# A change to a kernel

A Trainium2 kernel in raw Bass. Each change is traced through the code before it is run; then its result is given, and at the end why.

## The inputs

From the reference program:

~~~python
D_MODEL = 1024
BATCH = 1
SEQ = 1024
DEPTH = 1
DEC_BATCH = 8
DEC_SEQ = 4
PAST_LEN = 4096
PAGE_SIZE = 128
EPS = 1e-6
M_HEADS = 4
M_HD = 128
M_DIM = M_HEADS * M_HD
M_CONV = 4
M_CHUNK = 64
N_HEADS = 8
N_KV = 2
N_HPG = N_HEADS // N_KV
N_HD = 64
N_DIM = N_HEADS * N_HD
CMP_BLK = 32
SEL_BLK = 64
TOPK = 16
WINDOW = 512
SEL_QBLK = 64
WIN_QBLK = 128
FORCE_SCORE = 1e4
NB = 32
MAX_DIST = 1024
MEM_LEN = 256
X_HEADS = 4
X_HD = D_MODEL // X_HEADS
D_FF = 2816
F_CONV = 3
IN_SIZES = (M_DIM, M_DIM, M_HEADS, M_HEADS, M_DIM, N_DIM, 2 * N_KV * N_HD, 2 * N_KV * N_HD, 2 * N_KV * N_HD, 3 * N_HEADS, D_MODEL, D_MODEL)
IN_DIM = 3 * M_DIM + 2 * M_HEADS + N_DIM + 6 * N_KV * N_HD + 3 * N_HEADS + 2 * D_MODEL
kernel_name = 'hybrid_mlstm_nsa_decoder_step'
~~~

The reference program's inputs, by name, type and shape:

~~~text
x_prompt: float32 [1, 1024, 1024]
x_sample: float32 [8, 4, 1024]
mem_prompt: float32 [1, 256, 1024]
cache_nsa_kv: float32 [1, 320, 128, 4, 2, 64]
cache_win_kv: float32 [1, 8, 512, 2, 2, 64]
state_mlstm_C: float32 [1, 8, 4, 128, 128]
state_mlstm_n: float32 [1, 8, 4, 128]
state_mlstm_m: float32 [1, 8, 4]
state_mlstm_conv: float32 [1, 8, 3, 512]
state_ffn_conv: float32 [1, 8, 2, 2816]
cache_mem_kv: float32 [1, 8, 256, 2, 4, 256]
page_table: int32 [8, 32]
rel_bias: float32 [32, 8]
norms: float32 [1, 6, 1024]
w_in: float32 [1, 1024, 4896]
m_gate_b: float32 [1, 2, 4]
m_conv_w: float32 [1, 4, 512]
m_conv_b: float32 [1, 512]
m_wq: float32 [1, 4, 128, 128]
m_wk: float32 [1, 4, 128, 128]
m_norm: float32 [1, 4, 128]
cmp_w1: float32 [1, 2, 2048, 64]
cmp_w2: float32 [1, 2, 64, 64]
cmp_pe: float32 [1, 2, 32, 64]
w_up_m: float32 [1, 512, 1024]
w_up_n: float32 [1, 512, 1024]
w_out: float32 [1, 1024, 1024]
x_wq: float32 [1, 1024, 1024]
x_wkv: float32 [1, 1024, 2048]
x_wo: float32 [1, 1024, 1024]
f_wu: float32 [1, 1024, 2816]
f_wg: float32 [1, 1024, 2816]
f_wd: float32 [1, 2816, 1024]
f_conv_w: float32 [1, 3, 2816]
f_conv_b: float32 [1, 2816]
~~~

## The kernel

This version passes the check below. Parts that the changes do not touch are left out, as marked.

~~~python
from contextlib import ExitStack, contextmanager
import concourse.bass as bass
import numpy as np
from concourse import mybir
F32 = mybir.dt.float32
I32 = mybir.dt.int32
F32R = mybir.dt.float32r
ACT = mybir.ActivationFunctionType
ALU = mybir.AluOpType
AX = mybir.AxisListType
ds = bass.ds
P = 128
D = 1024
KD = D // P
TP = 1024
NTILE = TP // P
NSEQ, TS = 8, 4
NS = NSEQ * TS
T = TP + NS
# ... lines 20 to 22 left out
MH, MD = 4, 128
NH, HD = 8, 64
NPAIR = NH // 2
CB = 32
SB = 64
TOPK = 16
WIN = 512
PAST, PAGE = 4096, 128
NPAGE = PAST // PAGE
NBUCKET, MAX_DIST = 32, 1024
MEM = 256
# ... lines 34 to 37 left out
CMP_SCALE = float(HD) ** -0.5
C_V, C_OG = 0, 516
# ... lines 40 to 42 left out
NFEAT = 12
# ... lines 44 to 56 left out
        ins = nc.tensor.matmul(out, w[a], x[b], start=first and n == 0, stop=last and n == 2)
# ... lines 58 to 61 left out
    def link(self, ins):
        self.n += 1
        ins.then_inc(self.sem, 1)
        self.eng.wait_ge(self.sem, self.base + self.n)
# ... lines 66 to 77 left out
def clear_runs(nc, used):
    numbers = sorted(s.num for s in used)
    first = [n for n in numbers if n - 1 not in numbers]
    last = [n for n in numbers if n + 1 not in numbers]
# ... lines 82 to 100 left out
def front(nc, A, K, consts, gains, pages, x, high, low, wlow, extra, ring, tokm, tokn, zm, zn, zhalf, hm, cw, gb, sm, psum):
# ... lines 102 to 115 left out
    with stage(nc, "front") as (ctx, sem):
# ... lines 117 to 125 left out
        S = {m: sem(m) for m in names}
# ... lines 127 to 243 left out
        def _(act):
# ... lines 245 to 282 left out
            for k in range(KD):
# ... lines 284 to 287 left out
                nc.scalar.activation(high[:, k, :], x[:, k, :], ACT.Copy, scale=gains[:, 0, k:k + 1]).then_inc(S["x_high"], 1)
# ... lines 289 to 292 left out
            nc.scalar.activation(rstd[:, 0:NTILE], rstd[:, 0:NTILE], ACT.Sqrt).then_inc(S["root_ready"], 1)
            nc.scalar.activation(rstd[0:NS, NTILE:n], rstd[0:NS, NTILE:n], ACT.Sqrt).then_inc(S["root_ready"], 1)
# ... lines 295 to 319 left out
            for j in range(2, nchunk):
# ... lines 321 to 327 left out
                if 7 <= j < 7 + MH:
                    act.wait_ge(S["conv_ready"], j - 6)
                    nc.scalar.activation(hm[:, j - 7, 0:TP], hm[:, j - 7, 0:TP], ACT.Silu).then_inc(S["silu_done"], 1)
# ... lines 331 to 336 left out
        def _(ve):
# ... lines 338 to 346 left out
            def drain_chunk(j):
                ve.wait_ge(S["chunk_ready"], j + 1)
                dst = (zm[:, j, :] if j < 4 else zn[:, j - 4, :]).rearrange("p (g t) -> p g t", g=NG)
                scale = CMP_SCALE if 4 <= j < 4 + NPAIR else 1.0
# ... lines 351 to 365 left out
            ve.wait_ge(S["root_ready"], 2)
            nc.vector.reciprocal(rstd[:, 0:NTILE], rstd[:, 0:NTILE])
            nc.vector.reciprocal(rstd[0:NS, NTILE:n], rstd[0:NS, NTILE:n]).then_inc(S["rstd_ready"], 1)
# ... lines 369 to 391 left out
            def convolve(c):
                ve.wait_ge(S["chunk_drained"], c + 1)
                conv.link(nc.vector.tensor_scalar(hm[:, c, 0:TP], zm[:, c, 0:TP], cw[:, c, 3:4], cw[:, c, 4:5], ALU.mult, ALU.add))
                for k in range(3):
                    d = 3 - k
                    ins = nc.vector.scalar_tensor_tensor(out=hm[:, c, d:TP], in0=zm[:, c, 0:TP - d], scalar=cw[:, c, k:k + 1],
# ... lines 398 to 413 left out
def mlstm(nc, A, O, K, N, zm, zn, hm, cw, wqk, tokm, tokn, sm, pages, psum):
    lf, b, a = sm["lf"], sm["b"], sm["a"]
    n = NTILE + 1
    R = NTILE * MH
    with stage(nc, "mlstm") as (ctx, sem):
        sb = lambda n, s: ctx.enter_context(nc.sbuf_tensor(n, s, F32))
        qT, kt = sb("qT", [P, MH, TP]), sb("kt", [P, NTILE, MH, MD])
        assert nc.sbuf_base == N["kv_at"] + 4 * NPAGE * 2 * PAGE
        kT = sb("kT", [P, MH, TP])
        xs, ys = sb("xs", [P, 4, NSEQ, 3 + TS]), sb("ys", [P, 4, NSEQ, TS])
        mnorm = sb("mnorm", [P, MH, MD])
        dec, kw = sb("dec", [P, 2, MH, P]), sb("kw", [P, 2, MH, MD])
        C, Ct = sb("C", [P, MH, MD + 1]), sb("Ct", [P, MH, P])
# ... lines 427 to 430 left out
        den, ss, r2, fac = sb("den", [P, R]), sb("ss", [P, R]), sb("r2", [P, R]), sb("fac", [P, R])
        sq = sb("sqs", [P, MH, MD])
        assert nc.sbuf_base <= W1_AT
        names = ("loaded", "conv_kept", "staged", "conv_steps", "conv_ready", "silu_done", "steps", "cum_ready",
                 "og_scaled", "ones_set", "q_ready", "k_ready", "q_copied", "k_copied", "kt_ready", "kt_copied",
# ... lines 436 to 442 stand in the diff
        wide = lambda bank: psum[:, bank:bank + 2, :].rearrange("p b (h t) -> p (b h) t", h=2)[:, :, 0:MD + 1]
        row4 = lambda bank: psum[:, bank, :].rearrange("p (h t) -> p h t", h=MH)
        per_all = lambda v: v.unsqueeze(1).to_broadcast([P, MH, P])
        va = lambda i, h: tokm[:, i, C_V + h * (MD + 1):C_V + (h + 1) * (MD + 1)]
# ... lines 447 to 454 stand in the diff
        num = kT
        def first_page(eng, e, g, done):
            eng.dma_start(N["kv"][:, e, :], A["pool"][ds(g, 1), :, 0:2 * PAGE].rearrange("a p x -> (a p) x")).then_inc(done, 16)
# ... lines 458 to 464 left out
        def pages_over_queries(eng, some, done):
            page = page_numbers(nc, eng, pages, some[0], len(some), N["n_pool"])
            eng.wait_ge(S["inter_ready"], NTILE)
# ... lines 468 to 470 left out
        def _(sp):
            sp.dma_start(xs[:, :, :, 0:3], A["m_state"]).then_inc(S["loaded"], 16)
            sp.dma_start(mnorm[:, :, :], A["m_norm"].partition_broadcast(P)).then_inc(S["loaded"], 16)
            sp.dma_start(O["p_mconv"], zm[:, :, TP - 3:TP]).then_inc(S["conv_kept"], 16)
# ... lines 475 to 479 left out
            sp.dma_start(O["zkv"], zn[:, 4:8, :]).then_inc(S["stored"], 16)
            sp.dma_start(O["tkv"], tokn[:, :, 0:2 * P]).then_inc(S["stored"], 16)
# ... lines 482 to 488 stand in the diff
            sp.wait_ge(S["stored"], 112)
        @block.gpsimd
        def _(pool):
            ones = tokm[:, 0:NTILE, C_V:C_V + MH * (MD + 1)].rearrange("p t (h v) -> p t h v", h=MH)[:, :, :, MD]
            nc.gpsimd.memset(ones, 1.0).then_inc(S["ones_set"], 1)
            pool.wait_ge(S["loaded"], 32)
# ... lines 495 to 501 left out
            def scale_output_gate(t):
                x = tokm[:, t, C_OG:C_OG + 512]
                nc.gpsimd.tensor_tensor(x, x, mnorm[:, :, :].rearrange("p h v -> p (h v)"), ALU.mult).then_inc(S["og_scaled"], 1)
            def gate(i):
                pool.wait_ge(S["og_scaled"], i + 1)
                pool.wait_ge(S["ss_ready"], i + 1)
                nc.gpsimd.tensor_tensor(chunk(num, i), chunk(num, i), tokm[:, i, C_OG:C_OG + 512].rearrange("p (h v) -> p h v", h=MH), ALU.mult
                                        ).then_inc(S["gated"], 1)
            def scale(i):
                nc.gpsimd.tensor_tensor(chunk(num, i), chunk(num, i), chunks(fac[:, :])[:, i, :].unsqueeze(2).to_broadcast([P, MH, MD]), ALU.mult
                                        ).then_inc(S["scaled_pool"], 1)
            weigh_keys(0)
            for i in range(1, NTILE):
                weigh_keys(i)
                scale_output_gate(i - 1)
                if i >= 3:
                    gate(i - 3)
            scale_output_gate(NTILE - 1)
            gate(NTILE - 3)
            gate(NTILE - 2)
            pool.wait_ge(S["factors_ready"], 1)
# ... lines 523 to 530 stand in the diff
                for j, (ready, copied) in enumerate((("q_ready", "q_copied"), ("k_ready", "k_copied"))):
                    if h:
                        pe.wait_ge(S[copied], h)
                    for c in range(2):
                        last = nc.tensor.matmul(psum[:, 2 * j + c, :], wqk[:, j, h, :], hm[:, h, c * 512:(c + 1) * 512], start=True, stop=True)
# ... lines 536 to 561 left out
            def update(i):
                pe.wait_ge(S["kw_ready"], i + 1)
                if i:
                    pe.wait_ge(S["C_ready"], i + 1)
                for h in range(MH):
                    last = nc.tensor.matmul(wide(2)[:, h, :], kw[:, i % 2, h, :], va(i, h), start=True, stop=True)
                last.then_inc(S["update_ready"], 1)
            def from_state(i):
                pe.wait_ge(S["C_ready"], i + 1)
                if i:
                    pe.wait_ge(S["num_ready"], i)
                for h in range(MH):
                    last = nc.tensor.matmul(wide(4)[:, h, :], qT[:, h, i * P:(i + 1) * P], C[:, h, :], start=True, stop=True)
                last.then_inc(S["inter_ready"], 1)
            def from_chunk(i):
# ... lines 577 to 579 left out
                else:
                    pe.wait_ge(S["intra_copied"], 2 * i)
# ... lines 582 to 601 left out
            nc.tensor.matmul(psum[:, GATE, 320:320 + R], K["last"][:, :], m1[:, :], start=True, stop=True)
            nc.tensor.matmul(psum[:, GATE, 320 + R:320 + 2 * R], K["last"][:, :], b[:, 0:NTILE, :].rearrange("p t h -> p (t h)"),
                             start=True, stop=True).then_inc(S["last_ready"], 1)
# ... lines 605 to 612 left out
            for i in range(NTILE):
                from_chunk(i)
                update(i)
                if i + 2 < NTILE:
                    spread_maxima(i + 2)
# ... lines 618 to 623 stand in the diff
            last.then_inc(S["C_turned"], 1)
            pe.wait_ge(S["intra_copied"], 2 * NTILE)
# ... lines 626 to 633 stand in the diff
                    last = nc.tensor.transpose(psum[:, out_bank(n), h * P:(h + 1) * P], num[:, h, i * P:(i + 1) * P], K["ident"][:, :])
                last.then_inc(S["turned"], 1)
        @block.scalar
        def _(act):
            def queries_keys(h):
                act.wait_ge(S["q_ready"], h + 1)
                nc.scalar.activation(qT[:, h, :].rearrange("p (c t) -> p c t", c=2), psum[:, 0:2, :], ACT.Copy).then_inc(S["q_copied"], 1)
                act.wait_ge(S["k_ready"], h + 1)
                nc.scalar.activation(kT[:, h, :].rearrange("p (c t) -> p c t", c=2), psum[:, 2:4, :], ACT.Copy, scale=MD ** -0.5
# ... lines 643 to 653 left out
            def copy_numerators(i):
                act.wait_ge(S["intra_ready"], i + 1)
                nc.scalar.activation(chunk(num, i), wide(6)[:, :, 0:MD], ACT.Copy).then_inc(S["intra_copied"], 1)
                nc.scalar.activation(den[:, MH * i:MH * (i + 1)], wide(6)[:, :, MD], ACT.Copy).then_inc(S["intra_copied"], 1)
            def squares(i):
# ... lines 659 to 661 left out
                for h in range(MH):
                    r = MH * i + h
                    ins = nc.scalar.activation(sq[:, h, :], num[:, h, i * P:(i + 1) * P], ACT.Square, accum_out=ss[:, r:r + 1])
                ins.then_inc(S["ss_ready"], 1)
# ... lines 666 to 671 stand in the diff
                nc.scalar.activation(chunk(hm, i), row4(out_bank(n)), ACT.Copy).then_inc(S["h_stored"], 1)
            queries_keys(0)
# ... lines 674 to 681 left out
            nc.scalar.activation(hm[:, :, TP:T], hm[:, :, TP:T], ACT.Silu).then_inc(S["silu_done"], 1)
# ... lines 683 to 687 left out
            for i in range(NTILE):
                copy_numerators(i)
                if i + 2 < NTILE:
# ... lines 691 to 701 stand in the diff
            ch, conv, run, tail = (Chain(ve, S[k]) for k in ("steps", "conv_steps", "run_steps", "tail"))
            def convolve_sample():
                for c in range(4):
                    nc.vector.tensor_copy(xs[:, c, :, 3:3 + TS], zm[:, c, TP:T].rearrange("p (b t) -> p b t", t=TS)).then_inc(S["staged"], 1)
                ve.wait_ge(S["staged"], 4)
                ve.wait_ge(S["loaded"], 32)
# ... lines 708 to 710 left out
                for k in range(3):
                    for c in range(4):
                        ins = nc.vector.scalar_tensor_tensor(out=ys[:, c, :, :], in0=xs[:, c, :, k:k + TS], scalar=cw[:, c, k:k + 1],
                                                             in1=ys[:, c, :, :], op0=ALU.mult, op1=ALU.add)
                    conv.link(ins)
                nc.vector.tensor_copy(hm[:, :, TP:T].rearrange("p c (b t) -> p c b t", t=TS), ys[:, :, :, :]).then_inc(S["conv_ready"], 1)
            def decays(i):
# ... lines 718 to 720 left out
                nc.vector.tensor_tensor(dec[:, i % 2, :, :], per_all(K["causal_t"][:, :]), row4(0), ALU.subtract).then_inc(S["dec_ready"], 1)
            def weigh_scores(i):
                ve.wait_ge(S["exp_done"], i + 1)
                ve.wait_ge(S["score_ready"], i + 1)
                nc.vector.tensor_tensor(dec[:, i % 2, :, :], dec[:, i % 2, :, :], row4(1), ALU.mult).then_inc(S["weighted"], 1)
            def next_state(i):
                ve.wait_ge(S["update_ready"], i + 1)
                ve.wait_ge(S["inter_ready"], i + 1)
                for h in range(MH):
                    r = MH * i + h
                    ins = nc.vector.scalar_tensor_tensor(out=C[:, h, :], in0=C[:, h, :], scalar=ex[:, SL, r:r + 1], in1=wide(2)[:, h, :],
# ... lines 732 to 734 left out
            def numerators(i):
                ve.wait_ge(S["intra_copied"], 2 * (i + 1))
                for h in range(MH):
# ... lines 738 to 740 left out
                    ins = nc.vector.scalar_tensor_tensor(out=x, in0=wide(4)[:, h, 0:MD], scalar=ex[:, SC, r:r + 1], in1=x, op0=ALU.mult, op1=ALU.add)
# ... lines 742 to 773 left out
            nc.vector.tensor_tensor(ex[:, SL, :], before, ML[:, :], ALU.subtract).then_inc(S["ex_ready"], 1)
            decays(0)
# ... lines 776 to 786 stand in the diff
                nc.vector.tensor_scalar(fac[:, r], fac[:, r], 1.0 / MD, EPS, ALU.mult, ALU.add).then_inc(S["square_ready"], 1)
            def row_factors(n, r):
                ve.wait_ge(S["root_ready"], n + 1)
                tail.link(nc.vector.reciprocal(fac[:, r], fac[:, r]))
                nc.vector.tensor_tensor(fac[:, r], fac[:, r], r2[:, r], ALU.mult).then_inc(S["factors_ready"], 1)
                ve.wait_ge(S["factors_ready"], n + 1)
            def scale(i):
                ve.wait_ge(S["gated"], i + 1)
                nc.vector.tensor_tensor(chunk(num, i), chunk(num, i), chunks(fac[:, :])[:, i, :].unsqueeze(2).to_broadcast([P, MH, MD]), ALU.mult
                                        ).then_inc(S["scaled"], 1)
            for i in range(LATE):
                weigh_scores(i + 1)
                if i + 2 < NTILE:
# ... lines 800 to 819 stand in the diff
BIASW = TP + P
NCMP = TP // CB
STRIPW, CSTRIPW, WSTRIPW = TP, NCMP + 4 * (NTILE - 1), WIN + P
def first_layer(nc, w1, psum, bank, at, width, kv, rows):
    for j in range(CB // 2):
        for g in range(2):
            last = nc.tensor.matmul(psum[g * HD:(g + 1) * HD, bank, at:at + width], w1[:, kv, j, :], rows(g, j),
# ... lines 827 to 833 left out
def states_and_blocks(nc, A, O, K, N, zn, hm, tokm, sm, pages, ring, tile_at, spare, psum):
# ... lines 835 to 837 left out
    with stage(nc, "sab") as (ctx, sem):
# ... lines 839 to 845 left out
        kv_in = [N["kv"], sb("kv1", [P, NPAGE, 2 * PAGE])]
# ... lines 847 to 858 left out
        wqk, mnorm = heads_weights(ring), dead("mnorm", [NS, MH, MD])
# ... lines 860 to 864 left out
        qT, kT = sb("qT", [P, MH, NS]), sb("kT", [P, MH, NS])
        kwm = dead("kwm", [NS, 2, MH * MD])
        dec, tmp = dead("dec", [NS, MH, NS]), dead("tmp", [NS, MH, NS])
        num, sq = sb("num", [NS, MH, MD]), sb("sq", [NS, MH, MD])
# ... lines 869 to 871 left out
        sc, wl, sl, emt, r1, r2, nq = (sb(n, [NS, MH]) for n in ("sc", "wl", "sl", "emt", "r1", "r2", "nq"))
# ... lines 873 to 879 left out
        S = {n: sem(n) for n in names}
        loaded = [sem(f"loaded{b}") for b in range(2)]
        loaded_soft = [N["soft"][f"c{b}"] for b in range(2)]
        block = ctx.enter_context(nc.Block())
        last = NTILE
        a, b = sm["a"][0:NS, last, :], sm["b"][0:NS, last, :]
        ones, ident = K["ones"], K["ident"]
        heads = lambda x: x.rearrange("p (h t) -> p h t", h=MH)
        wide = psum[0:NS, 6:8, :].rearrange("p b (h t) -> p (b h) t", h=2)[:, :, 0:MD + 1]
        va = tokm[0:NS, last, C_V:C_V + MH * (MD + 1)].rearrange("p (h v) -> p h v", h=MH)
        per_head = lambda v, n: v.unsqueeze(2).to_broadcast([NS, MH, n])
        per_all = lambda v: v.unsqueeze(1).to_broadcast([NS, MH, NS])
        SP_N, POOL_N, ACT_N = 12, 12, 8
# ... lines 893 to 895 left out
        def load(eng, n, first, count, done):
            page = page_numbers(nc, eng, pages, n * NPAGE + first, count, N["n_pool"])
            if n >= 2:
                eng.wait_ge(S["layer1_ready"], 2 * (n - 1))
            for e, g in zip(range(first, first + count), page):
                eng.dma_start(kv_in[n % 2][:, e, :], A["pool"][ds(g, 1), :, 0:2 * PAGE].rearrange("a p x -> (a p) x")
                              ).then_inc(done[n % 2], 16)
        def pages_before(n, part):
            return sum(part(m) for m in range(1, n + 1) if m % 2 == n % 2)
        def turn_pairs(copy, kv):
            for g in range(2):
                for odd in range(2):
                    copy(pairs[odd * HD:(odd + 1) * HD, kv, g, 0:NPR],
                         zn[g * HD:(g + 1) * HD, Q_KCMP - 4 + kv, odd:TP:2]).then_inc(S["turned_pairs"], 1)
# ... lines 910 to 939 left out
        def _(pe):
# ... lines 941 to 973 left out
            def first(n, kv):
                if kv == 0 and n == 0:
                    pe.wait_ge(N["w1_ahead"], 16)
                    pe.wait_ge(N["kv_ahead"], 16 * NPAGE)
# ... lines 978 to 985 stand in the diff
                elif n:
                    pe.wait_ge(S["act_ready"], 2 * (n - 1) + kv + 1)
                c = lambda g, j: slice((2 * kv + g) * PAGE // 2 + j * PAGE // CB, (2 * kv + g) * PAGE // 2 + (j + 1) * PAGE // CB)
                first_layer(nc, w1, psum, layer1_bank(n, kv), 0, NB, kv, lambda g, j: kv_in[n % 2][:, :, c(g, j)]).then_inc(S["layer1_ready"], 1)
            def second(n):
                pe.wait_ge(S["act_ready"], 2 * n + 2)
                if n:
                    pe.wait_ge(S["copied"], n + 1)
                else:
                    pe.wait_ge(S["copied"], 1)
                nc.tensor.matmul(psum[:, 2, 0:NB], w2[:, 0, :], act_out[:, n % 2, 0, :], start=True, stop=True)
                nc.tensor.matmul(psum[:, 2, P:2 * P], act_out[:, n % 2, 1, :], w2[:, 1, :], start=True, stop=True
                                 ).then_inc(S["layer2_ready"], 1)
# ... lines 999 to 1006 left out
            def from_state(heads):
                pe.wait_ge(N["C_ahead"], 16)
                for h in heads:
                    for q in range(NSEQ):
                        c = slice(h * NS + q * TS, h * NS + (q + 1) * TS)
                        mm = nc.tensor.matmul(psum[:, 7, c], C[:, q, h, :], qT[:, h, q * TS:(q + 1) * TS], start=True, stop=True)
                mm.then_inc(S["inter_ready"], 1)
# ... lines 1014 to 1031 left out
            def update(q):
                pe.wait_ge(S["masked_ready"], q + 1)
                if q == 0:
                    pe.wait_ge(S["num_read"], 1)
                if q >= 2:
                    pe.wait_ge(S["updated"], q - 1)
                for h in range(MH):
                    mm = nc.tensor.matmul(psum[:, 6 + q % 2, h * MD:(h + 1) * MD], kwm[:, q % 2, h * MD:(h + 1) * MD], va[:, h, 0:MD],
                                          start=True, stop=True)
                mm.then_inc(S["update_ready"], 1)
            def turn_out():
                pe.wait_ge(S["gated_ready"], 1)
                for h in range(MH):
                    mm = nc.tensor.transpose(psum[:, 5, h * NS:(h + 1) * NS], num[:, h, :], ident[0:NS, 0:NS])
                mm.then_inc(S["turned"], 1)
            queries_keys()
            first(0, 0)
            first(0, 1)
# ... lines 1050 to 1054 left out
            last_entries()
            first(1, 0)
            bias_part(0)
# ... lines 1058 to 1084 stand in the diff
            def bias_part(q):
                act.wait_ge(S["vec_ready"], q + 1)
                nc.scalar.activation(onehot[0:NH, q * BP:(q + 1) * BP], psum[0:NH, 2, 0:BP], ACT.Copy).then_inc(S["vec_copied"], 1)
            def gelu(n, kv):
                act.wait_ge(S["layer1_ready"], 2 * n + kv + 1)
                if n >= 2:
                    act.wait_ge(S["layer2_ready"], n - 1)
                nc.scalar.activation(act_out[:, n % 2, kv, :], psum[:, layer1_bank(n, kv), 0:NB], ACT.Gelu_apprx_tanh, bias=pb[:, kv:kv + 1]
                                     ).then_inc(S["act_ready"], 1)
            for g in range(2):
                act.dma_start(pairs[:, :, g, NPR:], A["cmp_pe"]).then_inc(S["pe_loaded"], 16)
            act.dma_start(mnorm[:, :, :], A["m_norm"].partition_broadcast(NS)).then_inc(S["small_loaded"], 16)
# ... lines 1097 to 1100 left out
            act.wait_ge(S["qk_ready"], 1)
            k = MD ** -0.5
# ... lines 1103 to 1116 stand in the diff
                nc.scalar.activation(dec[:, h, :], dec[:, h, :], ACT.Exp, bias=sm["a"][0:NS, last, h:h + 1]).then_inc(S["exps_ready"], 1)
            act.wait_ge(S["differences_ready"], 1)
            for v in (sc, emt, wl, sl):
# ... lines 1120 to 1136 stand in the diff
            def signal(ins, name):
                ins.then_inc(S[name], 1)
                ve.wait_ge(S[name], 1)
            def blocks(n):
                ve.wait_ge(S["layer2_ready"], n + 1)
                nc.vector.tensor_copy(N["kc"][:, n, :], psum[:, 2, 0:NB])
                nc.vector.tensor_copy(N["vc"][:, n, :], psum[:, 2, P:2 * P]).then_inc(S["copied"], 1)
# ... lines 1144 to 1148 left out
            def update(q):
                ve.wait_ge(S["update_ready"], q + 1)
                if q + 2 < NSEQ:
                    mask(q + 2)
                ch.link(nc.vector.tensor_tensor(C[:, q, :, :], C[:, q, :, :], slb[:, q, :].unsqueeze(2).to_broadcast([P, MH, MD]), ALU.mult))
                nc.vector.tensor_tensor(C[:, q, :, :], C[:, q, :, :], heads(psum[:, 6 + q % 2, :]), ALU.add).then_inc(S["updated"], 1)
            nc.vector.memset(va[:, :, MD], 1.0)
            nc.vector.tensor_tensor(tmp[:, :, :], per_all(ident[0:NS, 0:NS]), per_head(a, NS), ALU.mult).then_inc(S["diag_a_ready"], 1)
# ... lines 1157 to 1179 left out
            signal(nc.vector.tensor_tensor(sl[:, :], m0[:, :], ML[:, 0:MH], ALU.subtract), "differences_ready")
# ... lines 1181 to 1184 left out
            nc.vector.tensor_tensor(dec[:, :, :], dec[:, :, :], heads(psum[0:NS, 3, 2 * P:3 * P]), ALU.mult)
            signal(nc.vector.tensor_tensor(kw[:, :, :], kw[:, :, :], per_head(wl[:, :], MD), ALU.mult), "weighted_ready")
            signal(nc.vector.tensor_tensor(slrow[:, :, :], K["slast8"][0:NS, 0:NSEQ].unsqueeze(2).to_broadcast([NS, NSEQ, MH]),
                                           sl[:, :].unsqueeze(1).to_broadcast([NS, NSEQ, MH]), ALU.mult), "scale_ready")
            mask(0)
            mask(1)
            ve.wait_ge(S["own2_ready"], 1)
# ... lines 1192 to 1200 stand in the diff
            ch.link(nc.vector.scalar_tensor_tensor(out=r2[:, :], in0=nq[:, :], scalar=-1.0, in1=nq[:, :], op0=ALU.mult, op1=ALU.max))
            ch.link(nc.vector.tensor_tensor(r2[:, :], r2[:, :], emt[:, :], ALU.max))
            ch.link(nc.vector.reciprocal(r2[:, :], r2[:, :]))
            ch.link(nc.vector.tensor_tensor(num[:, :, :], num[:, :, :], per_head(r2[:, :], MD), ALU.mult))
            ch.link(nc.vector.tensor_tensor(sq[:, :, :], num[:, :, :], num[:, :, :], ALU.mult))
            ch.link(nc.vector.tensor_reduce(r1[:, :], sq[:, :, :], AX.X, ALU.add))
            signal(nc.vector.tensor_scalar(r1[:, :], r1[:, :], 1.0 / MD, EPS, ALU.mult, ALU.add), "square_ready")
            ve.wait_ge(S["scale_spread"], 1)
            ch.link(nc.vector.tensor_copy(slb[:, :, :], psum[:, 3, 0:NSEQ * MH].rearrange("p (b h) -> p b h", h=MH)))
# ... lines 1210 to 1229 stand in the diff
    src = A["bias_vec"][h:h + 1, 0:STRIPW]
    return bass.AP(tensor=src.tensor, offset=src.offset, ap=[[1, P], [1, STRIPW]])
def backwards(x):
    last = list(x.ap[-1])
# ... lines 1234 to 1245 left out
    after = dict(zip(gaps, own))
# ... lines 1247 to 1255 left out
def sparse_attention(nc, A, O, K, N, zn, hm, tokn, gates, pages, on, ring, tile_at, hm_at, cmp_at, psum):
    items = sparse_items()
    at = {x: u for u, x in enumerate(items)}
    U = len(items)
    NBUF = 3
    FIRST, REST = slice(0, 2), slice(2, None)
    CH = 4 * PAGE
    LASTC = CHUNKS - 1
    NBLK = PAST // SB
    CMPK, WINK, NK = CHUNKS, CHUNKS + 1, CHUNKS + 2
# ... lines 1266 to 1268 left out
    def keys(u):
        br, p, t = items[u]
        first = 0 if br == SEL else max(0, t - WIN // P)
# ... lines 1272 to 1294 left out
    scaled = [u for u in range(U) if items[u][0] in (CMP, SEL, SLIDE)]
# ... lines 1296 to 1302 left out
    with stage(nc, "nsa") as (ctx, sem):
# ... lines 1304 to 1314 left out
        kv = (tile_at("na_kv0", [P, 4, 2 * CH], hm_at), kv1)
# ... lines 1316 to 1328 left out
        wt, fac, least, tot = sb("wt", [P, 2, NK]), sb("fac", [P, 2, NK]), sb("least", [P, 2]), sb("tot", [P, 2])
# ... lines 1330 to 1334 left out
        S = {n: sem(n) for n in names}
# ... lines 1336 to 1352 left out
        def load(eng, m, mine, done):
            _, s, c = chunk(m)
            page = [g for b in range(mine[0][0], mine[-1][0] + 1)
                    for g in page_numbers(nc, eng, pages, (4 * s + b) * NPAGE + 4 * c, 4, N["n_pool"])]
            slot_free(eng, m)
            for (b, p), g in zip(mine, page):
                eng.dma_start(kv[m % 2][:, b, 2 * PAGE * p:2 * PAGE * (p + 1)],
                              A["pool"][ds(g, 1), :, 2 * PAGE:4 * PAGE].rearrange("a p x -> (a p) x")).then_inc(done[m % 2], 16)
        @block.sync
        def _(sp):
# ... lines 1363 to 1377 left out
            sp.dma_start(A["hm_spill"], hm).then_inc(S["hm_kept"], 16)
            load_chunk(0)
            load_strip(1)
            for u in range(U):
# ... lines 1382 to 1390 left out
                if br == PAGES:
# ... lines 1392 to 1394 left out
                    elif m % 2 == 0:
                        slot_free(sp, m)
                        sp.dma_start(hm, A["hm_spill"]).then_inc(S["hm_back"], 16)
# ... lines 1398 to 1655 left out
        def _(ve):
# ... lines 1657 to 1700 left out
            def page_logits(u):
# ... lines 1702 to 1707 left out
                blocks = lambda t: t.rearrange("p (b t) -> p b t", t=SB)
# ... lines 1709 to 1880 left out
def merge(nc, A, h, high, low, hm, on, x_half, gated, dst_high, dst_low, over, ring, acc):
# ... lines 1882 to 1884 left out
    with stage(nc, "merge") as (ctx, sem):
# ... lines 1886 to 1888 left out
        sg = ctx.enter_context(nc.sbuf_tensor("mg_gate", [P, T], F32))
# ... lines 1890 to 1893 left out
        S = {n: sem(n) for n in names}
# ... lines 1895 to 1990 left out
        def _(ve):
# ... lines 1992 to 2003 left out
            for u, (r, i) in enumerate(units):
# ... lines 2005 to 2008 left out
                gate = gated[:, i, :] if r == 0 else sg[:, :]
# ... lines 2010 to 2019 left out
def out_and_query(nc, A, K, gains, high, low, y, x, x_low, qx, half, mem, mem_halves, key_high, key_low, ring, psum):
# ... lines 2021 to 2029 left out
    with stage(nc, "oq") as (ctx, sem):
# ... lines 2031 to 2039 left out
        S = {m: sem(m) for m in names}
# ... lines 2041 to 2236 left out
        def _(ve):
# ... lines 2238 to 2264 left out
            def scale(g):
                ve.wait_ge(S["spread_ready"], g + 1)
                ve.wait_ge(S["y_copied"], NG * 4 + 4 * (g + 1))
                r = psum[:, SUM[0], 64:64 + GW].unsqueeze(1).to_broadcast([P, 4, GW])
                for c in (slice(0, 4), slice(4, 8)):
                    nc.vector.tensor_tensor(y[:, c, col(g)], y[:, c, col(g)], r, ALU.mult).then_inc(S["scaled"], 1)
# ... lines 2271 to 2356 left out
        S = {n: sem(n) for n in names}
# ... lines 2358 to 2426 left out
def cross(nc, A, O, K, qx, mk, mv, kv, qz, vo, ox, ring, psum):
    units = [(i, h) for i in range(NTILE) for h in range(XH)]
    U = len(units)
    DC = KD // XH
    NRING, NPB = 4, 3
    KEYS_AT, VALUES_AT, OUT_AT = (4, 12), (20, 28), (23, U - 1)
    with stage(nc, "x") as (ctx, sem):
# ... lines 2434 to 2436 left out
        sp_, spt = sb("sp", [P, MEM]), sb("spt", [P, 2, P])
# ... lines 2438 to 2441 left out
        S = {n: sem(n) for n in names}
        loaded = [sem(f"loaded{j}") for j in range(NRING)]
# ... lines 2444 to 2575 left out
        def _(ve):
# ... lines 2577 to 2580 left out
            def scale(u):
                s = sums[:, u % NPB:u % NPB + 1]
                ve.wait_ge(S["exp_ready"], u + 1)
                nc.vector.reciprocal(s, s).then_inc(S["inverted"], 1)
                ve.wait_ge(S["inverted"], u + 1)
                nc.vector.tensor_scalar(p[:, u % NPB, :], p[:, u % NPB, :], s, None, ALU.mult).then_inc(S["probs_ready"], 1)
# ... lines 2587 to 2632 left out
def feed_forward(nc, A, O, K, gains, ox, high, low, x, y, mid, mid_low, small, extra, spare, ring, tile_at, psum):
# ... lines 2634 to 2658 left out
    with stage(nc, "ff") as (ctx, sem):
# ... lines 2660 to 2688 left out
        S = {m: sem(m) for m in names}
# ... lines 2690 to 2827 left out
        def _(act):
# ... lines 2829 to 2872 left out
            def gelu(i, g):
                act.wait_ge(S["conv_ready"], count[(UP(i), g)])
                c = cv_of(i)[:, col(g)]
                nc.scalar.activation(c, c, ACT.Gelu_apprx_tanh).then_inc(S["gelu_ready"], 1)
# ... lines 2877 to 2998 left out
        def _(ve):
# ... lines 3000 to 3029 left out
            def scale(g):
                ve.wait_ge(S["spread_ready"], g + 1)
                ve.wait_ge(S["y_copied"], NG * 4 + 4 * (g + 1))
                r = psum[:, SUM, 64:64 + GW].unsqueeze(1).to_broadcast([P, 4, GW])
                for c in (slice(0, 4), slice(4, 8)):
                    nc.vector.tensor_tensor(y[:, c, col(g)], y[:, c, col(g)], r, ALU.mult).then_inc(S["scaled"], 1)
# ... lines 3036 to 3051 left out
            def convolve(i, g):
# ... lines 3053 to 3068 left out
                for k in (1, 0):
                    d = 2 - k
                    f = max(a, d)
                    ins = nc.vector.scalar_tensor_tensor(out=cv[:, f:b], in0=u[:, f - d:b - d], scalar=taps[:, i, k:k + 1],
# ... lines 3073 to 3086 left out
            def gate(i, g):
                v = (GATE(i), g)
                wait_step(ve, *v)
                ve.wait_ge(S["factored"], count[v])
                if i < 2:
                    ve.wait_ge(x_stored[g], 16)
                nc.vector.tensor_tensor(mid[:, i, col(g)], bank(v), cv_of(i)[:, col(g)], ALU.mult).then_inc(S["mid_stored"], 1)
# ... lines 3094 to 3105 left out
            def drain(u, g):
# ... lines 3107 to 3111 left out
                else:
                    ins = nc.vector.tensor_tensor(z[:, f, col(g)], z[:, f, col(g)], bank(v), ALU.add)
# ... lines 3114 to 3250 left out
def build(nc, A, O):
    with ExitStack() as ctx:
# ... lines 3253 to 3259 left out
        psum = ctx.enter_context(nc.psum_tensor("psum", [P, 8, 512], F32))
# ... lines 3261 to 3267 left out
        hm, zm = low[:, 0:4, :], low[:, 4:8, :]
        x = low
        late = ctx.enter_context(ExitStack())
        zn = sb("zn", [P, NFEAT - 4, T], late)
# ... lines 3272 to 3274 left out
        tokm = sb("tokm", [P, NTILE + 1, C_OG + 512], early)
# ... lines 3276 to 3283 left out
        with ExitStack() as c:
            N = {"n_pool": A["pool"].shape[0],
                 "soft": {n: ctx.enter_context(nc.semaphore(n)) for n in ("c0", "c1", "n0", "n1")}}
            N.update({n: ctx.enter_context(nc.semaphore(n)) for n in ("w1_ahead", "C_ahead", "kv_ahead")})
# ... lines 3288 to 3291 left out
            N.update(block_views(tile_at("blocks", [P, BLOCKS_W], place["tokm"])))
# ... lines 3293 to 3319 left out
        with ExitStack() as c:
            mk, mv = sb("mk", [P, KD, MEM], c), sb("mv", [P, 2, D], c)
            kv = tile_at("x_kv", [P, 4, KD * MEM], high_at)
# ... lines 3323 to 3364 left out
def lay_out(v):
# ... lines 3366 to 3412 left out
    blocks = PAST + qd[:, None] - (np.arange(P) * CB + CB - 1)[None, :]
# ... lines 3414 to 3449 left out
def kernel(**inputs):
# ... lines 3451 to 3461 left out
    R = {n: r["out_" + n] for n in OUTS}
# ... lines 3463 to 3480 left out
~~~

## The check

Each version is built for the chip and then run in the instruction-level simulator with its race detector on. The run must end, and the outputs must be finite and agree with the reference within bounds. A version can fail by a data race, a semaphore race, a deadlock, NaN or inf, wrong values, a read of memory that it has not written, or a refusal by the build. The simulator fills memory that was never written with NaN and refuses most reads of bytes that still belong to an earlier tile.

## Change 1, to the kernel above

~~~diff
--- before.py
+++ after.py
@@ -436,7 +436,7 @@
                  "rows_ready", "run_steps", "m1_ready", "m1_copied", "last_ready", "carried", "mct_ready", "mrows_ready",
                  "ex_ready", "weights_ready", "mb_ready", "dec_ready", "exp_done", "score_ready", "weighted", "kw_ready", "update_ready",
                  "inter_ready", "intra_ready", "C_ready", "num_ready", "ss_ready", "tail", "square_ready", "root_ready",
-                 "intra_copied", "gated", "factors_ready", "scaled", "scaled_pool", "turned", "h_stored", "C_turned", "finished",
+                 "intra_copied", "gated", "factors_ready", "scaled", "scaled_pool", "scaled_act", "state_copied", "turned", "h_stored", "C_turned", "finished",
                  "stored")
         S = {n: sem(n) for n in names}
         block = ctx.enter_context(nc.Block())
@@ -447,8 +447,8 @@
         chunks = lambda v: v.rearrange("p (i h) -> p i h", h=MH)
         SC, EMT, WL, SL = range(4)
         GATE, LASTS, ROWS = 7, 7, 7
-        POOL_SCALES, VE_SCALES, LATE = (0, 1, 2, 3), (4, 5, 6), NTILE - 1
-        OUT_ORDER = (0, 4, 1, 5, 2, 6, 3, 7)
+        POOL_SCALES, ACT_SCALES, VE_SCALES, LATE = (0, 1, 2), (3,), (4, 5, 7, 6), NTILE - 1
+        OUT_ORDER = (0, 3, 1, 4, 2, 5, 7, 6)
         out_bank = lambda n: (0, 1, 6, 7)[n % 4]
         chunk = lambda x, i: x[:, :, i * P:(i + 1) * P]
         EARLY_ROWS, LATE_ROWS = slice(0, MH * LATE), slice(MH * LATE, R)
@@ -482,7 +482,8 @@
             sp.dma_start(O["winp"], A["winp"]).then_inc(S["stored"], 16)
             pages_over_keys(sp, N["kv_ahead"])
             pages_over_queries(sp, range(0, NPAGE // 2), N["kv_ahead"])
-            sp.wait_ge(S["finished"], 2)
+            sp.wait_ge(S["finished"], 1)
+            sp.wait_ge(S["state_copied"], 1)
             sp.dma_start(O["p_C"], Ct[:, :, :]).then_inc(S["stored"], 16)
             sp.dma_start(O["p_n"], cn[:, :]).then_inc(S["stored"], 16)
             sp.dma_start(O["p_m"], mc[0:1, NTILE, :]).then_inc(S["stored"], 16)
@@ -523,8 +524,6 @@
             for i in POOL_SCALES:
                 pool.wait_ge(S["gated"], i + 1)
                 scale(i)
-                if i == 2:
-                    gate(NTILE - 1)
         @block.tensor
         def _(pe):
             def project_head(h):
@@ -618,6 +617,8 @@
                 from_state(i)
                 if i + 2 < NTILE:
                     scores(i + 2)
+            for _ in range(3):
+                nc.tensor.matmul(psum[:, 0, :], zn[:, 0, 0:P], zn[:, 0, 0:512], start=True, stop=True)
             pe.wait_ge(S["C_ready"], NTILE + 1)
             for h in range(MH):
                 last = nc.tensor.transpose(psum[:, 2, h * P:(h + 1) * P], C[:, h, 0:MD], K["ident"][:, :])
@@ -626,8 +627,10 @@
             for n, i in enumerate(OUT_ORDER):
                 if i in POOL_SCALES:
                     pe.wait_ge(S["scaled_pool"], i + 1)
+                elif i in ACT_SCALES:
+                    pe.wait_ge(S["scaled_act"], 1)
                 else:
-                    pe.wait_ge(S["scaled"], i - VE_SCALES[0] + 1)
+                    pe.wait_ge(S["scaled"], VE_SCALES.index(i) + 1)
                 if n >= 4:
                     pe.wait_ge(S["h_stored"], n - 3)
                 for h in range(MH):
@@ -666,6 +669,14 @@
             def root(n, r):
                 act.wait_ge(S["square_ready"], n + 1)
                 nc.scalar.activation(fac[:, r], fac[:, r], ACT.Sqrt).then_inc(S["root_ready"], 1)
+            def scale(i):
+                act.wait_ge(S["factors_ready"], 1)
+                act.wait_ge(S["gated"], i + 1)
+                for h in range(MH):
+                    r = MH * i + h
+                    x = num[:, h, i * P:(i + 1) * P]
+                    ins = nc.scalar.activation(x, x, ACT.Copy, scale=fac[:, r:r + 1])
+                ins.then_inc(S["scaled_act"], 1)
             def store_turned(n):
                 i = OUT_ORDER[n]
                 act.wait_ge(S["turned"], n + 1)
@@ -691,11 +702,13 @@
                     exponents(i + 2)
                 if i == LATE:
                     root(0, EARLY_ROWS)
+                    for j in ACT_SCALES:
+                        scale(j)
                 squares(i)
-            store_turned(0)
-            store_turned(1)
+            act.wait_ge(S["C_turned"], 1)
+            nc.scalar.activation(Ct[:, :, :], row4(2), ACT.Copy).then_inc(S["state_copied"], 1)
             root(1, LATE_ROWS)
-            for n in range(2, NTILE):
+            for n in range(NTILE):
                 store_turned(n)
         @block.vector
         def _(ve):
@@ -776,11 +789,12 @@
             weigh_scores(0)
             decays(1)
             ve.wait_ge(S["weights_ready"], 1)
-            def row_squares(i, r):
+            def row_divisors(i, r):
                 ve.wait_ge(S["num_ready"], i + 1)
                 tail.link(nc.vector.scalar_tensor_tensor(out=r2[:, r], in0=den[:, r], scalar=-1.0, in1=den[:, r], op0=ALU.mult, op1=ALU.max))
                 tail.link(nc.vector.tensor_tensor(r2[:, r], r2[:, r], ex[:, EMT, r], ALU.max))
                 tail.link(nc.vector.reciprocal(r2[:, r], r2[:, r]))
+            def row_squares(i, r):
                 ve.wait_ge(S["ss_ready"], i + 1)
                 tail.link(nc.vector.tensor_tensor(fac[:, r], ss[:, r], r2[:, r], ALU.mult))
                 tail.link(nc.vector.tensor_tensor(fac[:, r], fac[:, r], r2[:, r], ALU.mult))
@@ -800,20 +814,28 @@
                     decays(i + 2)
                 next_state(i)
                 numerators(i)
+            def scale_late():
+                ve.wait_ge(S["og_scaled"], NTILE)
+                for h in range(MH):
+                    r = MH * LATE + h
+                    x = num[:, h, LATE * P:(LATE + 1) * P]
+                    ins = nc.vector.scalar_tensor_tensor(out=x, in0=x, scalar=fac[:, r:r + 1], in1=tokm[:, LATE, C_OG + h * MD:C_OG + (h + 1) * MD],
+                                                         op0=ALU.mult, op1=ALU.mult)
+                ins.then_inc(S["scaled"], 1)
+            row_divisors(LATE - 1, EARLY_ROWS)
             row_squares(LATE - 1, EARLY_ROWS)
             next_state(LATE)
             row_factors(0, EARLY_ROWS)
             numerators(LATE)
             fin = Chain(ve, S["finished"])
             fin.link(nc.vector.tensor_copy(cn[:, :], C[:, :, MD]))
+            row_divisors(LATE, LATE_ROWS)
             scale(VE_SCALES[0])
             row_squares(LATE, LATE_ROWS)
             scale(VE_SCALES[1])
             row_factors(1, LATE_ROWS)
-            ve.wait_ge(S["C_turned"], 1)
-            fin.link(nc.vector.tensor_copy(Ct[:, :, :], row4(2)))
-            scale(VE_SCALES[2])
-            scale(LATE)
+            scale_late()
+            scale(VE_SCALES[3])
             ve.wait_ge(S["h_stored"], NTILE)
             fin.link(nc.vector.memset(sq[:, 0, 0:1], 0.0))
 BRANCHES = CMP, SEL, SLIDE = range(3)
@@ -978,8 +1000,9 @@
                 elif kv == 0:
                     pe.wait_ge(loaded[n % 2], 16 * pages_before(n, hard))
                     pe.wait_ge(loaded_soft[n % 2], 16 * pages_before(n, soft))
-                if n == 1:
+                if n == 1 and kv == 0:
                     pe.wait_ge(S["qk_copied"], 3)
+                elif n == 1:
                     pe.wait_ge(S["q_read"], 1)
                 elif n == 2:
                     pe.wait_ge(S["act_ready"], kv + 1)
@@ -1058,27 +1081,41 @@
             first(1, 1)
             bias_part(1)
             from_state((0, 1))
+            first(2, 0)
             bias_part(2)
-            from_state((2, 3))
+            first(2, 1)
             bias_part(3)
-            first(2, 0)
             own_second()
             second(0)
-            first(2, 1)
+            second(1)
+            first(3, 0)
+            second(2)
+            first(3, 1)
+            from_state((2, 3))
+            first(4, 0)
             turn_inter()
-            second(1)
+            second(3)
             from_step()
+            first(4, 1)
             spread_scales()
-            for n in range(3, NSEQ):
-                first(n, 0)
-                second(n - 1)
-                if n < 7:
-                    update(2 * (n - 3))
-                if n == 5:
-                    turn_out()
-                first(n, 1)
-                if n < 7:
-                    update(2 * (n - 3) + 1)
+            update(0)
+            update(1)
+            first(5, 0)
+            second(4)
+            update(2)
+            first(5, 1)
+            update(3)
+            update(4)
+            turn_out()
+            first(6, 0)
+            second(5)
+            update(5)
+            first(6, 1)
+            update(6)
+            update(7)
+            first(7, 0)
+            second(6)
+            first(7, 1)
             second(NSEQ - 1)
         @block.scalar
         def _(act):
@@ -1103,14 +1140,17 @@
             nc.scalar.activation(qT[:, :, :], heads(psum[:, 3, 0:P]), ACT.Copy).then_inc(S["qk_copied"], 1)
             nc.scalar.activation(kT[:, :, :], heads(psum[:, 3, P:2 * P]), ACT.Copy, scale=k).then_inc(S["qk_copied"], 1)
             nc.scalar.activation(kw[:, :, :], heads(psum[0:NS, 4, :]), ACT.Copy, scale=k).then_inc(S["qk_copied"], 1)
+            load(act, 2, SP_N, ACT_N, loaded)
             act.wait_ge(S["bias_ready"], 1)
             for kv in range(2):
                 nc.scalar.activation(act_own[:, kv, :], psum[:, kv, OWN_AT:OWN_AT + NCMP], ACT.Gelu_apprx_tanh, bias=pb[:, kv:kv + 1]
                                      ).then_inc(S["own_act"], 1)
             gelu(0, 0)
             gelu(0, 1)
-            load(act, 2, SP_N, ACT_N, loaded)
             bias_part(0)
+            gelu(1, 0)
+            gelu(1, 1)
+            load(act, 3, SP_N, ACT_N, loaded)
             bias_part(1)
             act.wait_ge(S["exponents_ready"], 1)
             for h in range(MH):
@@ -1120,17 +1160,17 @@
                 nc.scalar.activation(v[:, :], v[:, :], ACT.Exp).then_inc(S["exps_ready"], 1)
             bias_part(2)
             bias_part(3)
-            for n in range(1, NSEQ):
+            for n in range(2, NSEQ):
                 gelu(n, 0)
-                if n == 1:
+                gelu(n, 1)
+                if n + 2 < NSEQ:
+                    load(act, n + 2, SP_N, ACT_N, loaded)
+                if n == 3:
                     act.wait_ge(S["inter_ready"], 2)
                     nc.scalar.activation(inter[:, :, :], heads(psum[:, 7, 0:P]), ACT.Copy).then_inc(S["inter_copied"], 1)
-                gelu(n, 1)
-                if n == 2:
+                if n == 4:
                     act.wait_ge(S["square_ready"], 1)
                     nc.scalar.activation(r1[:, :], r1[:, :], ACT.Sqrt).then_inc(S["root_ready"], 1)
-                if n + 2 < NSEQ:
-                    load(act, n + 2, SP_N, ACT_N, loaded)
         @block.vector
         def _(ve):
             ch = Chain(ve, S["steps"])
@@ -1192,9 +1232,11 @@
             nc.vector.tensor_copy(N["kcmp"], psum[:, 2, 0:NCMP])
             nc.vector.tensor_copy(N["vcmp"], psum[:, 2, P:2 * P]).then_inc(S["copied"], 1)
             blocks(0)
+            blocks(1)
+            blocks(2)
             ve.wait_ge(S["inter_turned"], 1)
             ch.link(nc.vector.tensor_tensor(num[:, :, :], heads(psum[0:NS, 5, :]), per_head(sc[:, :], MD), ALU.mult))
-            blocks(1)
+            blocks(3)
             ve.wait_ge(S["intra_ready"], 1)
             ch.link(nc.vector.tensor_tensor(num[:, :, :], num[:, :, :], wide[:, :, 0:MD], ALU.add))
             signal(nc.vector.tensor_tensor(nq[:, :], nq[:, :], wide[:, :, MD], ALU.add), "num_read")
@@ -1210,20 +1252,23 @@
             ch.link(nc.vector.tensor_copy(sl8[:, :], psum[0:NSEQ, 3, 64:64 + 2 * MH]))
             ch.link(nc.vector.tensor_tensor(n8[:, :, :], n8[:, :, :], sl8[:, 0:MH].unsqueeze(2).to_broadcast([NSEQ, MH, MD]), ALU.mult))
             signal(nc.vector.tensor_tensor(n8[:, :, :], n8[:, :, :], heads(psum[0:NSEQ, 4, :]), ALU.add), "norm_ready")
-            ve.wait_ge(S["inter_ready"], 2)
-            for n in range(2, 6):
-                blocks(n)
-                update(2 * n - 4)
-                if n == 2:
-                    ve.wait_ge(S["root_ready"], 1)
-                    ch.link(nc.vector.reciprocal(r1[:, :], r1[:, :]))
-                    ch.link(nc.vector.tensor_tensor(num[:, :, :], num[:, :, :], per_head(r1[:, :], MD), ALU.mult))
-                    ch.link(nc.vector.tensor_tensor(num[:, :, :], num[:, :, :], mnorm[:, :, :], ALU.mult))
-                    signal(nc.vector.tensor_tensor(num[:, :, :], num[:, :, :], heads(tokm[0:NS, last, C_OG:C_OG + 512]), ALU.mult), "gated_ready")
-                update(2 * n - 3)
-                if n == 4:
-                    ve.wait_ge(S["turned"], 1)
-                    nc.vector.tensor_copy(hm[:, :, TP:T], heads(psum[:, 5, 0:P]))
+            update(0)
+            update(1)
+            blocks(4)
+            update(2)
+            ve.wait_ge(S["root_ready"], 1)
+            ch.link(nc.vector.reciprocal(r1[:, :], r1[:, :]))
+            ch.link(nc.vector.tensor_tensor(num[:, :, :], num[:, :, :], per_head(r1[:, :], MD), ALU.mult))
+            ch.link(nc.vector.tensor_tensor(num[:, :, :], num[:, :, :], mnorm[:, :, :], ALU.mult))
+            signal(nc.vector.tensor_tensor(num[:, :, :], num[:, :, :], heads(tokm[0:NS, last, C_OG:C_OG + 512]), ALU.mult), "gated_ready")
+            update(3)
+            update(4)
+            blocks(5)
+            update(5)
+            ve.wait_ge(S["turned"], 1)
+            nc.vector.tensor_copy(hm[:, :, TP:T], heads(psum[:, 5, 0:P]))
+            update(6)
+            update(7)
             blocks(6)
             blocks(7)
 def bias_source(A, h):
~~~

### Trace

1. The hunks, in order.
 - mlstm names: two semaphores, `scaled_act` and `state_copied`.
 - Constants: pool scales chunks 0-2, ACT scales 3, Vector scales 4, 5, 7, 6; `OUT_ORDER` is permuted.
 - sp: waits `finished` 1 and `state_copied` 1.
 - Pool: `gate(NTILE - 1)` goes.
 - PE: three matmuls into bank 0 from `zn`; new waits per chunk.
 - ACT: `scale(3)`, and the `Ct` copy from bank 2.
 - Vector: `row_squares` is split, `scale_late` is added, the `Ct` copy leaves.
 - sab PE: `first(1, kv)` waits are split by kv; first/second/update are reordered.
 - sab ACT: loads 2 and 3 and gelu(1) come earlier; the inter copy moves to n=3, the root to n=4.
 - sab Vector: blocks and updates are reordered; the wait `inter_ready` 2 goes.

2. Dummy matmuls into bank 0. Could Vector's `decays(7)` still be reading `row4(0)`? It is issued in Vector trip i=5. In trip 6, `weigh_scores(7)` waits `exp_done` 8, which exponents(7) on ACT gives after `decays(7)`; then `next_state(6)` raises `C_ready`. PE's `from_state(7)` waits `C_ready` 8 before the dummies. Closed. Operands `zn[:, 0, 0:P]` and `zn[:, 0, 0:512]` were drained in the front stage; 128 rows, 512 fp32 columns, one bank. `start=True` makes them overwrite. The later transpose into bank 0 (`out_bank(0)`) follows on PE, and the Trainium skill's TensorE page says matmuls start and complete in program order.

3. Gates and scales. Pool gates 0..4 in the loop, then 5 and 6, so `gated` ends at 7. Waits: ACT scale(3) needs 4; Vector scale(4), scale(5), scale(6) need 5, 6, 7; pool needs up to 3. None needs 8.
 - Chunk 7: `scale_late` waits `og_scaled` 8, so the scaled gate in `tokm` is complete. `row_squares(7)` waited `ss_ready` 8, so ACT's squares have read the chunk. `row_factors(1)` waits `factors_ready` 2 after writing `fac` columns 28-31. The product num × fac × gate is what gate and scale gave. Both tensors are SBUF starting at partition 0.
 - Vector's `scaled` counts: 4→1, 5→2, 7→3, 6→4, matching `VE_SCALES.index(i) + 1`.

4. ACT scale(3). It waits `factors_ready` 1, reads `fac` columns 12-15, and writes chunk 3 after `gated` 4. A cycle? `factors_ready` 1 needs `root(0)`, issued just before on ACT, and Vector's `next_state(7)`, which needs `update_ready` 8 and `inter_ready` 8 from PE. PE needs no ACT work after `copy_numerators(7)` for these. `numerators(7)` waits `intra_copied` 16, already issued. No cycle. PE waits `scaled_act` 1 before transposing chunk 3.

5. `Ct`. ACT waits `C_turned` 1, copies bank 2 and signals; PE later writes only banks 0, 1, 6, 7. `C_turned` needs `next_state(7)` alone. `finished` 1 is the `cn` copy, so sp reads `cn` and `Ct` only after their writers. The last `fin.link` waits its own count of 2.

6. Output turns. PE at n=4 waits `h_stored` 1, which comes after ACT's `root(1)`, which needs `square_ready` 2 from Vector after scale(4). Vector waits on no turn until `h_stored` 8. No loop. The `row_divisors` reads of `den` stand after `num_ready`, and r2's links precede `row_squares`.

7. sab: `first(1, 0)` without `q_read`. Bank choice is in `layer1_bank`, left out. For n≥2 the waits show the bank of (0, kv) reused; n=1 uses others. The new split gives kv 0 the bank that ACT's copies (banks 3, 4) release and kv 1 the one that `q_read` releases. If kv 0's bank held the data that `q_read` covers, this would be a race; the printed lines do not show that. kv 1 still has `qk_copied` 3, since PE waited on it in `first(1, 0)`.

8. sab start. ACT load(2) waits `layer1_ready` 2, from `first(0, 0)` and `first(0, 1)`, which need only data ahead. gelu(1, 1) waits `layer1_ready` 4; PE's `first(1, 1)` follows `bias_part(0)` and needs `q_read`, which the old PE also took before `bias_part(0)`, so it cannot need the exps. load(3) also needs 4. `bias_part(1)` then follows on ACT, while PE waits `vec_copied` at most as ACT provides. `first(2, 0)` needs `act_ready` 1 and the n=2 pages. The sync and pool load order is left out; the ACT share is already issued.

9. Middle. second(0) needs `act_ready` 2 and `copied` 1; second(1) needs 4 and `copied` 2 (blocks(0)). `first(3, 0)` needs `act_ready` 5: gelu(2, 0) has `layer1_ready` 5 and `layer2_ready` 1. second(2) needs 6 and `copied` 3. `first(3, 1)` gives `layer1_ready` 8, so gelu(3, *) and load(5) run; then `from_state((2, 3))` gives `inter_ready` 2 for the inter copy. `first(4, 0)` needs `act_ready` 7. `turn_inter` consumes the inter copy, giving `inter_turned`; Vector stands there after blocks(2), which second(2) fed. second(3) needs `act_ready` 8 and `copied` 4, and feeds blocks(3). `from_step` feeds `num_read`.

10. The removed `inter_ready` 2 wait. Vector's updates overwrite C, which `from_state` reads. Vector has waited `inter_turned`, which follows `inter_copied`, which follows `inter_ready` 2. Ordered.

11. Updates. update(0) and update(1) need `num_read` 1 and masks 1, 2. PE second(4) needs `act_ready` 10 and `copied` 5, then feeds Vector blocks(4). PE update(2) needs `masked_ready` 3 and `updated` 1; update(4) needs 5 and `updated` 3, met by Vector update(2) before its root wait. ACT's root at n=4 follows load(6), which needs `layer1_ready` 10: `first(4, 1)`, already past. `turn_out` then gets `gated_ready`.
 - Next: second(5) needs `copied` 6 (blocks(4)); PE update(5) needs `updated` 4; Vector blocks(5) needs second(5), which precedes. update(7) needs `updated` 6, from Vector update(5) after blocks(5). PE does not wait for anything later.
 - End: second(6) needs `act_ready` 14 and `copied` 7; second(7) needs 16 and `copied` 8, from blocks(6). load(7) needs `layer1_ready` 12 from `first(5, 1)`. All eight blocks and updates appear once.

12. Buffers. `act_out[n % 2]` is guarded by `layer2_ready` n-1; kv slots by `layer1_ready` 2(n-1), and the next same-parity load cannot raise `loaded` before `first(n, 1)`. Banks 4 and 5 are safe from the earlier gelu(1): PE has waited `act_ready` 4 in second(1) before `turn_inter`.

13. Weighing. Every count traced closes. The riskiest access is `first(1, 0)` writing its bank without `q_read`, resting on the left-out `layer1_bank`; a second doubt is the unseen sync and pool load order before the earlier `first(2, 0)`. If either fails, the first would be a race and the second a hang. The visible pairing of `qk_copied` with kv 0 and `q_read` with kv 1 supports a pass. The dummy matmuls are closed by `C_ready` 8 and do not touch a result. The forecast is that the version passes.

Verdict before the run: it passes the check (chance of passing: 75 in 100).

### Result

The version passed the check. It also gave the right result on a Trainium2 chip.

## Why change 1 passed

A near version failed with a data race:

~~~text
RaceCondition: Single-core race (core 0)
WRITE(first_pages_2256) without proper synchronization with prior op READ(qT) which is PE instruction #1810, but this WRITE is only synchronized with PE instructions through #1808. The current op is SDMA packets on HWDGE queue of SP (qSPDynamicHW) engines 0,1,2,3,4,5,6,7,8,9,10,11,12,13,14,15 (#73 on engine 0).
Prior Instruction I-2892 :  PE Matmult out=[dt.float32@psum_set:[[4096, 128], [1, 512]]] in=[dt.float32@qT_set:[[4096, 128], [1, 512]], dt.float32@qT_set:[[4096, 128], [1, 128]]] start_tensor_calc=True stop_tensor_calc=True tile_size=(128, 128) tile_position=(0, 0) 
[cut]
~~~

From that version to this one:

~~~diff
--- before.py
+++ after.py
@@ -619,5 +619,5 @@
                     scores(i + 2)
             for _ in range(3):
-                nc.tensor.matmul(psum[:, 0, :], qT[:, 0, 0:P], qT[:, 0, 0:512], start=True, stop=True)
+                nc.tensor.matmul(psum[:, 0, :], zn[:, 0, 0:P], zn[:, 0, 0:512], start=True, stop=True)
             pe.wait_ge(S["C_ready"], NTILE + 1)
             for h in range(MH):
~~~

The place most easily broken is the three added matmuls on PE. They come after the last `from_state(i)`, whose matmuls raise `inter_ready`. The page loads in `pages_over_queries` wait `eng.wait_ge(S["inter_ready"], NTILE)` and then write `first_pages`. By the message, those bytes overlap `qT`.

In the near version the added matmuls read `qT[:, 0, 0:P]` and `qT[:, 0, 0:512]` after that increment. The message shows the result: the SP queue's write is synchronized with PE only through #1808, while the read of `qT` is PE instruction #1810. #1808 is the last matmul of `from_state(7)`, so #1810 is the second of the three added matmuls.

The passing line is `nc.tensor.matmul(psum[:, 0, :], zn[:, 0, 0:P], zn[:, 0, 0:512], start=True, stop=True)`. It reads `zn`, so the last `qT` read is again one that `inter_ready` covers.

The output side holds too: bank 0's last Vector reader is `decays(7)`, ordered before the added matmuls through `exp_done`, `C_ready` and `from_state(7)`. The rule comes from the message and the code: a wait covers only reads up to its increment.

The trace in hindsight. The forecast was right. Step 2 treated the added matmuls and closed bank 0, but for the operand it said only that `zn` was "drained in the front stage". It never asked whether a later write takes the operand's bytes, the risk the near run shows for `qT`.

Step 7 said of the banks that "n=1 uses others" and rested on the left-out `layer1_bank`; step 8 left the sync and pool load order open. The pass settles both doubts for the simulator, and the chip run gave the right result. Step 12 likewise rests its bank claim partly on `layer1_bank`.

Recounted: `scaled` 1 to 4 for chunks 4, 5, 7, 6; `gated` ends at 7; `layer1_ready` 8 after `first(3, 1)`; `act_ready` 16 at the end.

To carry over. When matmuls are added after the increment that frees an operand's buffer for a DMA, check who next writes the bytes of each operand and whether that writer's wait covers the new reads, as well as who uses the output bank.
